# A change to a kernel

A Trainium2 kernel in raw Bass. Each change is traced through the code before it is run; then its result is given, and at the end why.

## The inputs

From the reference program:

~~~python
D_MODEL = 1024
BATCH = 1
SEQ = 256
DEPTH = 2
EXPAND = 2
WIDTH = EXPAND * D_MODEL
HEAD_DIM = 128
A_HEADS = WIDTH // HEAD_DIM
B_HEADS = WIDTH // HEAD_DIM
N_A = DEPTH // 2
N_B = DEPTH - N_A
CHUNK = 64
Q_BLOCK = 128
EPS = 1e-6
HEAD_DIM_2 = 64
A_HEADS_2 = 8
A_KV_HEADS = 2
A_WIDTH = A_HEADS_2 * HEAD_DIM_2
A_KV_WIDTH = A_KV_HEADS * HEAD_DIM_2
IDX_HEADS = 4
IDX_DIM = 64
IDX_SCALE = (IDX_HEADS * IDX_DIM) ** -0.5
TOPK_MAX = 256
POOL_WINDOWS = (2, 4, 8, 16)
POOL_GROUP = 128
POOL_WIDTH = POOL_GROUP * len(POOL_WINDOWS)
EVEN_MIX_WIDTH = A_WIDTH + POOL_WIDTH
EVEN_IN_COLS = A_WIDTH + 2 * A_KV_WIDTH + IDX_HEADS * IDX_DIM + IDX_DIM + IDX_HEADS + POOL_WIDTH
C_HEADS = 16
C_WIDTH = C_HEADS * HEAD_DIM_2
D_FF = -(-8 * D_MODEL // (3 * 256)) * 256
N_EVEN = (DEPTH + 1) // 2
N_ODD = DEPTH // 2
_drawn_inputs = setup_inputs
def setup_inputs(seed=0):
    out = dict(first_inputs(seed))
    for name, value in second_inputs(seed + 1).items():
        if name != "x":
            out[name + "_2"] = value
    return out
def setup_inputs(seed=0):
    import zlib
    import numpy as np
    out = dict(_drawn_inputs(seed))
    spreads = {}
    factors = {'norm_g': 4.352,
     'a_onorm_g': 6.526,
     'kv_mod_b': 7.15,
     'kv_norm_g': 8.0,
     'kv_fb': 3.01,
     'k_norm_g': 8.0,
     'b_q_norm_g': 8.0,
     'ev_q_norm_g_2': 5.831,
     'ev_k_norm_g_2': 8.0,
     'norm_ffn_g_2': 5.614,
     'ev_pool_scale_2': 5.528}
    for name, (base, spread) in spreads.items():
        noise = np.random.default_rng([zlib.crc32(name.encode()), seed]).standard_normal(out[name].shape)
        drawn = base * np.exp(spread * noise) if base else spread * noise
        out[name] = __import__('jax').numpy.asarray(drawn.astype(out[name].dtype))
    for name, factor in factors.items():
        out[name] = (out[name] * factor).astype(out[name].dtype)
    return out
~~~

## The kernel

This version passes the check below. Parts that the changes do not touch are left out, as marked.

~~~python
from contextlib import ExitStack
import numpy as np
import concourse.bass as bass
from concourse import mybir
from concourse.alu_op_type import AluOpType as ALU
ACT = mybir.ActivationFunctionType
F32 = mybir.dt.float32
F32R = mybir.dt.float32r
I32 = mybir.dt.int32
X = mybir.AxisListType.X
P = 128
D = 1024
T = 256
NT = T // P
KD = D // P
W = 2048
HA = W // P
CHUNK = 64
NC = T // CHUNK
HALF = 512
# ... lines 21 to 31 left out
LOW = -3e38
NRAW = 3
PIECE = 2048
NSPLIT = 4
PART = PIECE // 2
ARRAY = 4096
# ... lines 38 to 75 left out
        out.extend((stage, e) for e in engines)
# ... lines 77 to 107 left out
def build(nc, a, const, mask, out):
    PIECES = weight_pieces()
    AT = {t: n for n, t in enumerate(PIECES)}
    UNITS = units()
    FIRST = {}
    for n, (s, _) in enumerate(UNITS):
        FIRST.setdefault(s, n)
    with ExitStack() as ctx:
        def sb(name, shape, dt=F32):
            return ctx.enter_context(nc.sbuf_tensor(name, shape, dt))
        def sem(name):
            return ctx.enter_context(nc.semaphore(name))
# ... lines 120 to 122 left out
        with nc.sbuf_tensor("act_f32", [P, 2, 16 * T], F32) as act_f32:
# ... lines 124 to 128 left out
        with nc.sbuf_tensor("big_rounded", [P, 5 * ARRAY], F32R) as big_r:
            pass
        big = sb("big", [P, 5, ARRAY])
# ... lines 132 to 139 left out
        with nc.sbuf_tensor("work_rounded", [P, 3584], F32R) as work_r:
            pass
        work = sb("work", [P, 3584])
        ident_r, ones_r, ones64_r, neg_after_r, neg_ones_r = (cst_r[:, n * P:(n + 1) * P] for n in range(5))
        ident, ones = ident_r.bitcast(F32), ones_r.bitcast(F32)
# ... lines 145 to 152 left out
        SELF, KV = 0, KD
        at = 0
        col = {}
        for vecs, base in ((VEC_A, 0), (VEC_B, 128)):
# ... lines 157 to 165 left out
        scale1, shift1 = small[:, 72:80], small[:, 80:88]
# ... lines 167 to 170 left out
        eps_t = small[:, 110:111]
# ... lines 172 to 179 left out
        ps = ctx.enter_context(nc.psum_tensor("ps", [P, 8, HALF], F32))
# ... lines 181 to 192 left out
        h_hi, h_lo, h_used = sem("h_hi_written"), sem("h_lo_written"), sem("keys_h_read")
# ... lines 194 to 200 left out
        unit_free = {"a": sem("unit_read_by_act"), "v": sem("unit_read_by_dve")}
# ... lines 202 to 218 left out
        for n, piece in enumerate(PIECES):
# ... lines 220 to 266 left out
        def wait_read(eng, stage, i):
            u = FIRST[stage] + i
            eng.wait_ge(unit_free[UNITS[u][1]], before(UNITS[u][1], u))
        half_use = {}
        unit_half = {}
        raw_use = {}
        for n, piece in enumerate(PIECES):
            if piece[0] == "mod":
                raw_use[n] = (mod_summed, 2 * piece[1] + piece[2] + 1)
            elif piece[0] != "pool_w":
# ... lines 277 to 283 left out
        S = {}
        def st(name):
            if name not in S:
                S[name] = sem(name)
# ... lines 288 to 294 stand in the diff
                     "ev_rel ev_relu ev_score_used ev_v_copied ev_v_turned "
                     "ev_mixed ev_scaled ev_pool_hi ev_pooled "
                     "ds_logits ds_max ds_exp ds_prob ds_turned ds_tcopied ds_o ds_out "
# ... lines 298 to 305 left out
        def piece_dma(n):
# ... lines 307 to 335 left out
            if kind in ("a_out", "b_out", "od_out"):
                w = {"a_out": "a_w_out", "b_out": "b_w_out", "od_out": "od_w_out_2"}[kind]
# ... lines 338 to 343 left out
        silu_g = grid(0)
        v_rows = [act_f32[:, t, KD * T:] for t in range(NT)]
        kst_sb = work[:, 0:512].rearrange("p (b t k) -> p b t k", b=2, t=2)
        att_sb = work[:, 512:1024].rearrange("p (b t c) -> p b t c", b=2, t=2)
# ... lines 348 to 354 stand in the diff
        kN, v2_rows, qN, silu_g2 = grid(0), big[:, 1, :].rearrange("p (t n) -> p t n", t=NT), grid(2), grid(3)
        h_sq = work[:, 0:1024].rearrange("p (b n) -> p b n", b=2)
        h_r = work[:, 1024:2048].rearrange("p (b n) -> p b n", b=2)
        f_a, f_b = work[0:HA, 2048:2048 + T], work[0:HA, 2304:2304 + T]
        neg_f = work[0:HA, 2688:2688 + T]
        lg = big[:, 4, 0:2 * S3].rearrange("p (b n) -> p b n", b=2)
        prob = big[:, 4, 768:768 + 3 * S3].rearrange("p (b n) -> p b n", b=3)
        probT = work[:, 2048:2048 + 2 * S3].rearrange("p (b n) -> p b n", b=2)
        evq = big[:, 0, 0:1024].rearrange("p (c t) -> p c t", c=4)
        evk = big[:, 0, 1024:1536].rearrange("p (g t) -> p g t", g=2)
        evqi = big[:, 0, 1536:2048].rearrange("p (c t) -> p c t", c=2)
        evki = big[:, 0, 2048:2304]
        evv = big[:, 0, 2304:2560].rearrange("p (t d) -> p t d", t=2)
        ev_w_rows, ev_v_rows = big[0:4, 0, 2560:2816], big[:, 0, 2816:3072]
        PAD = 16
        u_pad = big[:, 1, 0:4 * (PAD + T)].rearrange("p (g t) -> p g t", g=4)
        run_a = big[:, 1, 1088:1088 + PAD + T]
        run_b = big[:, 1, 1360:1360 + PAD + T]
# ... lines 373 to 414 left out
        def _(pool):
# ... lines 416 to 430 left out
            def split_output(i, full, done, freed, chunk):
                pool.wait_ge(done, i + 1)
                pool.tensor_copy(act_hi[:, chunk, :], full).then_inc(st("out_hi"), 1)
                outs[0] += 1
                pool.wait_ge(st("out_hi"), outs[0])
# ... lines 436 to 443 stand in the diff
                pair = slice(2 * u, 2 * u + 2)
                wait_read(pool, "norm1", u)
                pool.tensor_copy(act_hi[:, pair, :], h_self[:, pair, :]).then_inc(self_hi, 1)
                pool.wait_ge(self_hi, u + 1)
                pool.tensor_tensor(act_lo[:, pair, :], h_self[:, pair, :], act_hi[:, pair, :].bitcast(F32),
                                   ALU.subtract).then_inc(self_lo, 1)
            for h in range(HA):
                if h == KD:
                    pool.wait_ge(unit_ready, FIRST["q"] + 8)
                split_output(h, o_full[:, h % 2, :], st("fx_out"), st("fx_split"), fox_chunk(h))
            def link(ins):
                then("pool", pool, ins)
# ... lines 456 to 460 left out
            for g in range(4):
# ... lines 462 to 471 left out
                pool.tensor_tensor(mixed[:, g, :], mixed[:, g, :], u[:, PAD:], ALU.subtract).then_inc(st("ev_mixed"), 1)
# ... lines 473 to 475 left out
            pool.tensor_scalar(far_r, causal[:, 0:P], -1.0, FAR, ALU.is_ge, ALU.mult).then_inc(st("sb_far"), 1)
# ... lines 477 to 487 left out
        def _(pe):
            unit = [0]
            def open_unit(stage):
                u = unit[0]
                assert UNITS[u][0] == stage, (u, UNITS[u], stage)
                if u >= 4:
                    pe.wait_ge(unit_free[UNITS[u - 4][1]], before(UNITS[u - 4][1], u - 4))
# ... lines 495 to 515 left out
            def fresh_features(dsts, halves, base, j, one_bank):
                if j < 2:
                    lo_sem, count, lag = h_lo, 4 * j, 6
                else:
                    lo_sem, count, lag = unit_free["v"], before("v", FIRST[f"norm{j}"]) - 1, 2
# ... lines 521 to 540 left out
            def features(dst, s, base):
                wh, wl = by_k(half_flat(w_hi, s)), by_k(half_flat(w_lo, s))
                for k in range(KD):
                    pe.matmul(dst, wh[:, k, :], act_hi[:, base + k, :], start=(k == 0), stop=False)
                    pe.matmul(dst, wh[:, k, :], act_lo[:, base + k, :], start=False, stop=False)
                wait_lo(s)
                for k in range(KD):
                    ins = pe.matmul(dst, wl[:, k, :], act_hi[:, base + k, :], start=False, stop=(k == KD - 1))
                return ins
            def project_features(stage, kind, base, fresh=None):
                bank = open_unit(stage)
                s = next_half(kind)
                if fresh is not None:
                    s2 = next_half(kind)
                    close_unit(fresh_features((bank[:, 0:T], bank[:, T:2 * T]), (s, s2), base, fresh, True), s2)
                    used(s)
                    used(s2)
                    return
                used(s, features(bank[:, 0:T], s, base))
# ... lines 560 to 568 stand in the diff
                    place = HALVES[s][1]
                    wh = by_k(w_hi[:, place * PART:(place + 2) * PART])
                    wl = by_k(w_lo[:, place * PART:(place + 2) * PART])
                    out_cols = slice(piece * T, (piece + 1) * T)
                    for t in range(NT):
                        dst, tok = banks[t][:, out_cols], slice(t * P, (t + 1) * P)
                        for k in range(KD):
                            pe.matmul(dst, act_hi[:, base + k, tok], wh[:, k, :], start=(k == 0), stop=False)
                            pe.matmul(dst, act_lo[:, base + k, tok], wh[:, k, :], start=False, stop=False)
                        if t == 0:
                            wait_lo(s2)
                        for k in range(KD):
                            ins = pe.matmul(dst, act_hi[:, base + k, tok], wl[:, k, :], start=False, stop=(k == KD - 1))
                        if piece == 1:
                            ins.then_inc(unit_ready, 1)
                            unit_half[unit[0] - 2 + t] = s2
                    if piece == 0:
                        used(s, ins)
                        half_use[s2] = half_use[s]
                    else:
                        used(s)
                        used(s2)
            def out_half(kind, chunk, first, last):
                s = next_half(kind)
                wh, wl = half_flat(w_hi, s), half_flat(w_lo, s)
                parts = [(y_bank(y_count[0] // 4, t, n), slice(t * P, (t + 1) * P), slice(n * HALF, (n + 1) * HALF))
                         for t in range(NT) for n in range(2)]
                if last:
                    wait_lo(s)
                for group in ([[p] for p in parts] if last else [parts]):
                    for dst, tok, cols_ in group:
                        pe.matmul(dst, act_hi[:, chunk, tok], wh[:, cols_], start=first, stop=False)
                        pe.matmul(dst, act_lo[:, chunk, tok], wh[:, cols_], start=False, stop=False)
                    if not last:
                        wait_lo(s)
                    for dst, tok, cols_ in group:
                        ins = pe.matmul(dst, act_hi[:, chunk, tok], wl[:, cols_], start=False, stop=last)
                        if last:
                            ins.then_inc(y_ready, 1)
                if last:
                    y_count[0] += 4
                    half_use[s] = (y_ready, y_count[0])
                else:
                    used(s, ins)
                return s
            def out_last_two(kind, chunks):
                halves = [next_half(kind) for _ in chunks]
                wait_lo(halves[-1])
                for p in range(4):
                    dst, tok = y_bank(y_count[0] // 4, p // 2, p % 2), slice(p // 2 * P, (p // 2 + 1) * P)
                    cols_ = slice(p % 2 * HALF, (p % 2 + 1) * HALF)
                    for s, chunk in zip(halves, chunks):
                        wh, wl = half_flat(w_hi, s), half_flat(w_lo, s)
                        pe.matmul(dst, act_hi[:, chunk, tok], wh[:, cols_], start=False, stop=False)
                        pe.matmul(dst, act_lo[:, chunk, tok], wh[:, cols_], start=False, stop=False)
                        ins = pe.matmul(dst, act_hi[:, chunk, tok], wl[:, cols_], start=False, stop=(s == halves[-1]))
                    ins.then_inc(y_ready, 1)
                y_count[0] += 4
                for s in halves:
                    half_use[s] = (y_ready, y_count[0])
                return halves[-1]
# ... lines 630 to 640 left out
            def out_project(kind, chunks, base, ready):
                for k in range(chunks):
                    ready(k)
                    if k < chunks - 2:
                        out_half(kind, base + k, k == 0, False)
                out_last_two(kind, (base + chunks - 2, base + chunks - 1))
# ... lines 647 to 675 left out
            pe.transpose(ps[:, 5, 0:KD], c_row, ident[0:KD, 0:KD]).then_inc(c_turned, 1)
# ... lines 677 to 689 left out
            for n in range(32):
# ... lines 691 to 696 left out
                if n == 4:
                    pe.wait_ge(rows_b_in, 16 * (len(VEC_B) + 4))
                    pe.transpose(ps[:, 4, P:2 * P], vec_rows[1], ident).then_inc(rows_turned, 1)
            def keys_turned(h):
                pe.wait_ge(st("kin_ready"), 2 * (h + 1))
                if h >= 2:
                    pe.wait_ge(st("kst_copied"), h - 1)
# ... lines 704 to 707 left out
            def scores(h):
                wait_read(pe, "a_q", h // 2)
                if h >= 2:
                    pe.wait_ge(st("att_masked"), h - 1)
                for t in range(NT):
                    sl = slice(t * P, (t + 1) * P)
                    ins = pe.matmul(ps[:, 4 + h % 2, sl], k_in[:, h, sl], q_dec[:, h, sl], start=True, stop=True)
                ins.then_inc(st("att_ready"), 1)
            def states(h, chunks):
                if chunks[0] == 0:
                    pe.wait_ge(st("kst_copied"), h + 1)
# ... lines 719 to 722 left out
                for n in chunks:
                    rows = slice(CHUNK * (n % 2), CHUNK * (n % 2) + CHUNK)
                    ins = pe.matmul(ps[:, h % 2, n * P:(n + 1) * P], kst_sb[rows, h % 2, n // 2, :],
                                    v_rows[n // 2][rows, h * P:(h + 1) * P], start=True, stop=True)
                ins.then_inc(st("even_states") if chunks[0] == 0 else st("state_ready"), 1)
            def outputs(h):
                pe.wait_ge(st("att_masked"), h + 1)
# ... lines 730 to 735 stand in the diff
                              start=True, stop=False)
                    for n in range(max(1, 2 * t), 2 * t + 2):
                        sl = slice(n * CHUNK, (n + 1) * CHUNK)
                        ins = pe.matmul(bank[:, sl], state[:, h % 2, n - 1, :], q_dec[:, h, sl],
# ... lines 740 to 747 stand in the diff
            pe.wait_ge(mod_read, 14)
            for i in range(HA + 3):
                if i < HA:
                    keys_turned(i)
                    scores(i)
                if 1 <= i <= HA:
                    states(i - 1, (0, 2))
                if 2 <= i <= HA + 1:
                    outputs(i - 2)
                if 1 <= i <= HA:
# ... lines 758 to 765 stand in the diff
                if 8 <= count < 16:
                    pe.wait_ge(st("hrstd_ready"), count)
                elif count >= 2:
                    pe.wait_ge(st("hrstd_ready"), count - 1)
                pe.matmul(square_bank(count), mat, h_sq[:, count % 2, :], start=True, stop=True)\
                    .then_inc(st("hssq_ready"), 1)
            pe.wait_ge(x_done, 4)
            for n in range(8):
                project_features("k", "kv", KV, 1 if n == 0 else None)
                if n >= 1:
                    head_square_sums(ones, n - 1)
# ... lines 777 to 785 stand in the diff
            used(s)
            pe.wait_ge(self_lo, 4)
            for n in range(8):
                project_features("g", "b_in", SELF)
            def fox_logits(h):
# ... lines 791 to 797 left out
                bank = ps[:, 5, :]
# ... lines 799 to 826 left out
            for i in range(HA + 5):
# ... lines 828 to 841 left out
                elif i < HA + 2:
                    spare = (unit[0] - 1) % 4
                    if i == HA:
                        wait_read(pe, "q", 6)
                        pe.wait_ge(unit_free["a"], before("a", unit[0] - 1))
# ... lines 847 to 952 left out
            def ev_out_chunk(c):
                if c == 4:
                    pe.wait_ge(unit_free["a"], before("a", unit[0] - 1))
                    pe.wait_ge(unit_free["v"], before("v", unit[0] - 1))
# ... lines 957 to 1058 left out
            def dense_half(i):
# ... lines 1060 to 1067 left out
                elif i < 19:
                    if i == 12:
                        pe.wait_ge(unit_free["a"], before("a", unit[0] - 1))
                        pe.wait_ge(unit_free["v"], before("v", unit[0] - 1))
# ... lines 1072 to 1106 left out
        def _(act):
            def link(ins):
                then("act", act, ins)
            split = [0]
            def advance(upto):
                while split[0] <= min(upto, len(HALVES) - 1):
                    s = split[0]
                    n = HALVES[s][0]
                    wait_loaded(act, n)
                    for r in (s, s + 1) if isinstance(HALVES[s][3], tuple) and HALVES[s][3][1] == 0 else (s,):
                        if previous_in(r) is not None:
                            act.wait_ge(*half_use[previous_in(r)])
                    act.activation(half_view(w_hi, s), HALVES[s][2], ACT.Copy).then_inc(hi_done, 1)
                    split[0] += 1
# ... lines 1121 to 1125 left out
            def ln_exp_tables():
                act.preload_act_table_set("natural_log_exp_and_others")
            def norm(j, base, scale, shift=None):
                ln_exp_tables()
                for t in range(NT):
                    for n in range(2):
# ... lines 1132 to 1136 left out
                        link(act.activation(square_out[:, sl], x[:, t, sl], ACT.Square, accum_out=ssum[:, n:n + 1]))
                        if n == 0:
                            link(act.activation(mean_eps, ssum[:, 0:1], ACT.Identity, scale=1.0 / D, bias=eps_t))
                    link(act.activation(rstd[:, t:t + 1], ssum[:, 1:2], ACT.Ln, scale=1.0 / D, bias=mean_eps))
                    act.activation(rstd[:, t:t + 1], rstd[:, t:t + 1], ACT.Exp, scale=-0.5).then_inc(rstd_done, 1)
                if j == 0:
                    advance(1)
                    act.wait_ge(mod_read, 4)
                for u in range(4):
                    act.wait_ge(unit_ready, FIRST[f"norm{j}"] + u + 1)
# ... lines 1147 to 1152 stand in the diff
                                      bias=0.0 if shift is None else shift[:, k:k + 1])
            act.wait_ge(c_turned, 1)
            act.activation(silu_c, ps[:, 5, 0:KD], ACT.Silu).then_inc(silu_c_ready, 1)
            norm(0, SELF, scale0, shift0)
            for u in range(8):
# ... lines 1158 to 1161 left out
                act.activation(k_in0[:, sl, :], bank.rearrange("p (h t) -> p h t", h=2), ACT.Sigmoid, scale=-1.0)\
                    .then_inc(unit_free["a"], 1)
            act.wait_ge(cols_ready, 2)
            link(act.activation(lb, lb_tmp, ACT.Sigmoid))
            link(act.activation(one_m_lb, lb_tmp, ACT.Sigmoid, scale=-1.0))
            act.wait_ge(st("sig_ready"), 8)
            ln_exp_tables()
            def logs(g):
                for h in range(4 * g, 4 * g + 4):
                    act.activation(fz_b[:, h, :], fz_b[:, h, :], ACT.Ln, scale=one_m_lb[:, h:h + 1],
                                   bias=lb[:, h:h + 1]).then_inc(st("ln_ready"), 1)
            def exps(g):
# ... lines 1174 to 1176 left out
                act.activation(k_in[:, sl, :], fz_b[:, sl, :], ACT.Exp, scale=-1.0).then_inc(st("exp_ready"), 1)
# ... lines 1178 to 1180 left out
            for g in range(4):
# ... lines 1182 to 1186 left out
                for u in (2 * g, 2 * g + 1):
                    bank = unit_of("a_i", u)
                    act.activation(v_rows[u % 2][:, (u // 2) * HALF:(u // 2 + 1) * HALF], bank, ACT.Copy)\
                        .then_inc(unit_free["a"], 1)
                if g >= 1:
                    exps(g - 1)
            for u in range(8):
                advance(unit_half[FIRST["a_q"] + u] + NSPLIT - 1)
                if u == 1:
                    exps(3)
            for u in range(8):
                bank = unit_of("a_g", u)
                if u == 0:
# ... lines 1200 to 1213 stand in the diff
                    act.wait_ge(st("kst_turned"), i + 1)
                    if i >= 2:
                        act.wait_ge(st("state_ready"), i - 1)
                    act.activation(kst_sb[:, i % 2, :, :], ps[:, 6 + i % 2, 0:T].rearrange(
                        "p (t k) -> p t k", t=2), ACT.Copy).then_inc(st("kst_copied"), 1)
                if 2 <= i < HA + 2:
# ... lines 1220 to 1235 stand in the diff
            def square_unit(stage, i):
                n = count[0]
                bank = unit_of(stage, i)
                if n >= 2:
                    act.wait_ge(st("hssq_ready"), n - 1)
                act.activation(h_sq[:, n % 2, :], bank, ACT.Square).then_inc(st("hsq_ready"), 1)
                count[0] += 1
            def scale_unit(n, size):
                act.wait_ge(st("hssq_ready"), n + 1)
                if n >= 2:
                    wait_read(act, *normed_units[n - 2])
                link(act.activation(h_r[:, n % 2, :], square_bank(n), ACT.Ln, scale=1.0 / size, bias=eps_t))
                act.activation(h_r[:, n % 2, :], h_r[:, n % 2, :], ACT.Exp, scale=-0.5).then_inc(st("hrstd_ready"), 1)
            for i in range(8):
# ... lines 1250 to 1261 stand in the diff
            link(act.activation(f_a, bank[0:HA, 0:T], ACT.Abs, bias=forget_b))
            link(act.activation(f_a, f_a, ACT.Exp, scale=-1.0))
            act.activation(f_a, f_a, ACT.Ln, bias=1.0).then_inc(st("f_ln"), 1)
            for u in range(8):
                bank = unit_of("g", u)
                act.activation(silu_g2[:, 2 * u:2 * u + 2, :], bank.rearrange("p (h t) -> p h t", h=2), ACT.Silu)\
                    .then_inc(unit_free["a"], 1)
            ln_exp_tables()
            advance(unit_half[FIRST["g"] + 7] + NSPLIT - 1)
            for i in range(HA + 5):
                if i >= 2 and i % 2 == 0 and i <= 16:
                    square_unit("q", (i - 2) // 2)
                if i >= 3 and i % 2 == 1 and i <= 17:
                    scale_unit(8 + (i - 3) // 2, P)
                if i >= 5:
# ... lines 1277 to 1280 left out
                    act.activation(probT[:, h % 2, :], ps[:, 6, 0:S3], ACT.Copy).then_inc(st("fx_tcopied"), 1)
                if 4 <= i < HA + 4:
# ... lines 1283 to 1286 left out
                    for t, q in enumerate((Q0, Q1)):
                        c = 2 * (h % 2) + t
                        ins = act.activation(prob[:, h % 3, q], lg[:, h % 2, q], ACT.Exp,
                                             bias=row_neg[:, c:c + 1], accum_out=row_sum[:, c:c + 1])
# ... lines 1291 to 1295 left out
            act.activation(evqi, bank.rearrange("p (c t) -> p c t", c=2), ACT.Copy).then_inc(unit_free["a"], 1)
            bank = unit_of("ev_i", 1)
            act.activation(evki, bank[:, 0:T], ACT.Copy)
            act.activation(ev_w_rows, bank[0:4, T:2 * T], ACT.Copy, scale=float((HIDX * HD2) ** -0.5))\
                .then_inc(unit_free["a"], 1)
            for h in range(HIDX):
# ... lines 1302 to 1306 left out
                act.activation(relu_s[:, h % 2, :], ps[:, 4 + h, 0:S3], ACT.Relu).then_inc(st("ev_relu"), 1)
            for u in range(2):
                bank = unit_of("ev_u", u)
                act.activation(u_pad[:, 2 * u:2 * u + 2, PAD:], bank.rearrange("p (g t) -> p g t", g=2), ACT.Copy)\
                    .then_inc(unit_free["a"], 1)
# ... lines 1312 to 1320 left out
            act.activation(evv, bank[:, T:2 * T].rearrange("p (t d) -> p t d", t=2), ACT.Copy)\
                .then_inc(unit_free["a"], 1)
            for pair in range(2):
                bank = unit_of("ev_pool", pair)
                for g in (2 * pair, 2 * pair + 1):
                    ins = act.activation(pooled[:, g, :], bank[:, (g % 2) * T:(g % 2 + 1) * T], ACT.Copy,
                                         scale=col["ev_pool_scale_2"][:, g:g + 1])
                ins.then_inc(unit_free["a"], 1)
            def ds_exps(p):
# ... lines 1330 to 1332 left out
                for e in range(2):
                    for t, q in enumerate((Q0, Q1)):
                        c = 2 * e + t
                        ins = act.activation(ds_prob[:, p % 2, e, q], ds_lg[:, e, q], ACT.Exp,
                                             bias=ds_neg[:, p % 2, c:c + 1], accum_out=ds_sum[:, p % 2, c:c + 1])
# ... lines 1338 to 1344 left out
            def ds_take_out(p):
# ... lines 1346 to 1349 left out
                act.activation(o_full[HD2:P, p % 2, :], ds_bank(p, 1)[HD2:P, 0:T], ACT.Copy).then_inc(st("ds_out"), 1)
# ... lines 1351 to 1379 left out
            def take_queries(u):
                bank = unit_of(f"od_q{u}", 0)
                act.activation(odq[:, 2 * u:2 * u + 2, :], bank.rearrange("p (h t) -> p h t", h=2), ACT.Copy,
                               scale=float(HD2 ** -0.5)).then_inc(unit_free["a"], 1)
            take_queries(0)
            for u in (0, 2):
                bank = unit_of("od_v", u)
                act.activation(odv[:, 0, (u // 2) * HALF:(u // 2 + 1) * HALF], bank, ACT.Copy)\
                    .then_inc(unit_free["a"], 1)
            last_v = unit_half[FIRST["od_v"] + 3]
            for p in range(HO // 2 + 1):
# ... lines 1391 to 1399 left out
                if p < HO // 2:
                    act.wait_ge(st("sb_z"), p + 1)
                    for h in (2 * p, 2 * p + 1):
# ... lines 1403 to 1407 left out
                        act.activation(sb_ln_t[e], sb_ln_t[e], ACT.Ln, bias=1.0).then_inc(st("sb_ln"), 1)
# ... lines 1409 to 1414 left out
        def _(dve):
            def link(ins):
                then("dve", dve, ins)
            split, piece_at = [0], [8]
            def advance(upto):
                while split[0] <= min(upto, len(HALVES) - 1):
                    s = split[0]
                    while piece_at[0] < HALVES[s][0]:
                        piece = PIECES[piece_at[0]]
                        piece_at[0] += 1
                        if piece[0] == "mod":
                            mod_sum(piece[1], piece[2])
                            if piece[2] == 1 and piece[1] not in (4, 14):
                                mod_take(piece[1] - 1)
                    dve.wait_ge(hi_done, s + 1)
                    dve.tensor_tensor(half_view(w_lo, s), HALVES[s][2], half_view(w_hi, s).bitcast(F32),
                                      ALU.subtract).then_inc(lo_done, 1)
                    split[0] += 1
# ... lines 1433 to 1437 left out
            def rstd_diagonal(j, t):
                dve.wait_ge(rstd_done, 2 * j + t + 1)
                dve.tensor_scalar(diag[:, t, :], ident, rstd[:, t:t + 1], None, ALU.mult).then_inc(diag_done, 1)
            def norm(j, base, scale, shift):
                for u in range(4):
# ... lines 1443 to 1446 left out
                    if shift is None:
# ... lines 1448 to 1452 left out
                        ins.then_inc(unit_free["v"], 1)
# ... lines 1454 to 1461 left out
                    dve.tensor_tensor(act_lo[:, base + 2 * u:base + 2 * u + 2, :],
                                      h_full[:, b, :].rearrange("p (k t) -> p k t", k=2),
                                      act_hi[:, base + 2 * u:base + 2 * u + 2, :].bitcast(F32),
                                      ALU.subtract).then_inc(h_lo, 1)
# ... lines 1466 to 1505 left out
            def mod_take(m):
# ... lines 1507 to 1513 left out
                dst, c, bias, b, gain = dest[m]
                if gain is None:
                    dve.tensor_tensor(dst[:, c:c + 4], bank[:, 0:4], bias[:, b:b + 4], ALU.add).then_inc(mod_read, 1)
                else:
                    link(dve.scalar_tensor_tensor(out=mod_tmp, in0=bank[:, 0:4], scalar=1.0, in1=bias[:, b:b + 4],
                                                  op0=ALU.add, op1=ALU.add))
                    dve.tensor_tensor(dst[:, c:c + 4], mod_tmp, gain, ALU.mult).then_inc(mod_read, 1)
# ... lines 1521 to 1526 left out
            dve.tensor_copy(cols[:, 0:ROWS_A], ps[:, 4, 0:ROWS_A]).then_inc(cols_ready, 1)
# ... lines 1528 to 1550 left out
            def scans(g):
# ... lines 1552 to 1559 left out
                dve.tensor_tensor(dst, part[:, :, CHUNK - 1:CHUNK].to_broadcast([P, 4 * NC, CHUNK]), part,
                                  ALU.subtract).then_inc(st("spread_ready"), 1)
            def decayed_keys(g):
# ... lines 1563 to 1566 left out
                for h in range(4 * g, 4 * g + 4):
                    for k in (k_in, k_st):
                        dve.scalar_tensor_tensor(out=k[:, h, :], in0=k_in0[:, h, :], scalar=one_m_lb[:, h:h + 1],
                                                 in1=k[:, h, :], op0=ALU.mult, op1=ALU.mult)\
                            .then_inc(st("kin_ready"), 1)
            scans(0)
            for g in range(4):
                e = unit_half[FIRST["a_i"] + 2 * g + 1]
# ... lines 1575 to 1580 left out
            for u in range(8):
                if u in (3, 5):
                    decayed_keys((u + 1) // 2)
                bank = unit_of("a_q", u)
# ... lines 1585 to 1606 stand in the diff
                        dve.wait_ge(st("o_ready"), i - 1)
                    dve.copy_predicated(att_sb[:, i % 2, :, :], att_mask[:, :, :],
                                        ps[:, 4 + i % 2, 0:T].rearrange("p (t c) -> p t c", t=2))\
                        .then_inc(st("att_masked"), 1)
                if 1 <= i < HA + 1:
# ... lines 1612 to 1615 left out
                    link(dve.tensor_copy(state[:, h % 2, 0, :], ps[:, h % 2, 0:P]))
                    for n in range(1, NC - 1):
                        ins = dve.scalar_tensor_tensor(out=state[:, h % 2, n, :], in0=state[:, h % 2, n - 1, :],
                                                       scalar=dl[:, h, n:n + 1], in1=ps[:, h % 2, n * P:(n + 1) * P],
                                                       op0=ALU.mult, op1=ALU.add)
# ... lines 1621 to 1626 left out
            def normed(stage, i, n, dst, gain):
# ... lines 1628 to 1633 left out
                dve.scalar_tensor_tensor(out=dst, in0=bank.rearrange("p (h t) -> p h t", h=2), scalar=gain,
                                         in1=h_r[:, n % 2, :].rearrange("p (h t) -> p h t", h=2),
                                         op0=ALU.mult, op1=ALU.mult).then_inc(unit_free["v"], 1)
# ... lines 1637 to 1643 left out
            dve.nop().then_inc(unit_free["v"], 1)
# ... lines 1645 to 1652 left out
            last_g = unit_half[FIRST["g"] + 7]
            for u in range(8):
                advance(unit_half[FIRST["g"] + u] + NSPLIT - 1)
            dve.wait_ge(unit_free["a"], before("a", FIRST["g"] + 7))
            def softmax_heads(pre, heads, bias, output):
                for i in range(heads + 4):
                    if i < heads:
# ... lines 1660 to 1663 left out
                        for t, q in enumerate((Q0, Q1)):
                            ins = dve.tensor_tensor_reduce(out=lg[:, i % 2, q], in0=ps[:, 4 + i % 2, q], in1=bias[:, q],
                                                           scale=1.0, scalar=LOW, op0=ALU.add, op1=ALU.max,
# ... lines 1667 to 1687 left out
            for i in range(HA + 6):
                if i >= 6:
                    fox_out(i - 6)
                if 4 <= i < HA + 4:
# ... lines 1692 to 1696 left out
                    for t, q in enumerate((Q0, Q1)):
                        ins = dve.tensor_tensor_reduce(out=lg[:, h % 2, q], in0=ps[:, 5, q], in1=causal[:, q],
                                                       scale=1.0, scalar=LOW, op0=ALU.add, op1=ALU.max,
# ... lines 1700 to 1705 left out
                if i >= 3 and i % 2 == 1 and i <= 17:
# ... lines 1707 to 1709 left out
                    dve.scalar_tensor_tensor(
                        out=qN[:, 2 * n:2 * n + 2, :], in0=bank.rearrange("p (h t) -> p h t", h=2), scalar=q_gain,
                        in1=h_r[:, n % 2, :].rearrange("p (h t) -> p h t", h=2), op0=ALU.mult, op1=ALU.mult)\
                        .then_inc(unit_free["v"], 1)
# ... lines 1714 to 1769 left out
            def ds_maxima(p):
                dve.wait_ge(st("ds_logits"), p + 1)
                for e in range(2):
                    for t, q in enumerate((Q0, Q1)):
                        c = 2 * e + t
                        ins = dve.tensor_tensor_reduce(out=ds_lg[:, e, q], in0=ds_bank(p, e)[:, q], in1=ev_bias_t[:, q],
                                                       scale=1.0, scalar=LOW, op0=ALU.add, op1=ALU.max,
# ... lines 1777 to 1813 left out
            def feed_forward(layer):
                for c in range(FC):
# ... lines 1816 to 1818 left out
                    dve.tensor_tensor(g, bank[:, T:2 * T], silu_a[:, c % 2, :], ALU.mult).then_inc(st("g_full"), 1)
# ... lines 1820 to 1824 left out
                    dve.tensor_tensor(act_lo[:, 8 + c % 8, :], g, act_hi[:, 8 + c % 8, :].bitcast(F32), ALU.subtract)\
                        .then_inc(unit_free["v"], 1)
            norm(3, SELF, col["norm_ffn_g_2"][:, 0:8], None)
# ... lines 1828 to 1830 left out
            norm(4, SELF, col["norm_mix_g_2"][:, 8:16], None)
            def take_keys(u):
                bank = unit_of(f"od_k{u}", 0)
                dve.tensor_copy(odk[:, 2 * u:2 * u + 2, :], bank.rearrange("p (h t) -> p h t", h=2))\
                    .then_inc(unit_free["v"], 1)
            take_keys(0)
            for u in (1, 3):
                bank = unit_of("od_v", u)
# ... lines 1839 to 1845 stand in the diff
                    dve.wait_ge(st("sb_o"), c + 1)
                    if c >= 2:
                        dve.wait_ge(st("sb_split"), c - 1)
                    dve.tensor_copy(o_full[0:HD2, c % 2, :], sb_bank(2 * c)[0:HD2, 0:T])
                    dve.tensor_copy(o_full[HD2:P, c % 2, :], sb_bank(2 * c + 1)[HD2:P, 0:T]).then_inc(st("sb_out"), 1)
                if p < HO // 2:
                    advance(last_v + NSPLIT + 2 * p - 1)
                    for h in (2 * p, 2 * p + 1):
                        e = h % 2
                        dve.wait_ge(st("sb_ln"), h + 1)
                        if p >= 1:
                            dve.wait_ge(st("sb_log"), h - 1)
                        dve.scalar_tensor_tensor(out=sb_brk[e], in0=sb_bank(h)[:, 0:S3], scalar=0.0, in1=sb_ln_t[e],
# ... lines 1859 to 1864 stand in the diff
            norm(5, SELF, col["norm_ffn_g_2"][:, 8:16], None)
            feed_forward(1)
            advance(len(HALVES))
            add_y(5, False)
def shape_constants():
    p = np.arange(P)
    ident = np.eye(P)
    ones = np.ones((P, P))
# ... lines 1873 to 1879 left out
    const = np.concatenate([ident, ones, ones64, neg_after, -ones, causal, go, count], axis=1).astype(np.float32)
# ... lines 1881 to 1903 left out
~~~

## The check

Each version is built for the chip and then run in the instruction-level simulator with its race detector on. The run must end, and the outputs must be finite and agree with the reference within bounds. A version can fail by a data race, a semaphore race, a deadlock, NaN or inf, wrong values, a read of memory that it has not written, or a refusal by the build. The simulator fills memory that was never written with NaN and refuses most reads of bytes that still belong to an earlier tile.

## Change 1, to the kernel above

~~~diff
--- before.py
+++ after.py
@@ -288,7 +288,7 @@
             return S[name]
         for name in ("sig_ready ln_ready scan_ready exp_ready spread_ready spread_exp kin_ready "
                      "out_hi ot_split fx_split ds_split sb_split kst_turned kst_copied att_ready att_masked even_states state_ready state_saved o_ready "
-                     "osq_ready ossq_ready orstd_ready o_used ot_ready "
+                     "osq_ready osq_hi osq_lo ossq_ready ossq_read orstd_ready o_used ot_ready "
                      "hsq_ready hssq_ready hrstd_ready "
                      "f_min f_ln nf_ready "
                      "fx_logits fx_max fx_exp fx_prob fx_turned fx_tcopied fx_o fx_out "
@@ -348,7 +348,9 @@
         state = work[:, 1024:1792].rearrange("p (b n v) -> p b n v", b=2, n=3)
         o_sq = work[:, 1792:2304].rearrange("p (b t) -> p b t", b=2)
         o_r = work[:, 2304:2816].rearrange("p (b t) -> p b t", b=2)
-        o_tmp = work[:, 2816:3072]
+        o_tmp = big[:, 1, 0:512].rearrange("p (b t) -> p b t", b=2)
+        o_sq_hi = big_r[:, ARRAY + 512:ARRAY + 1024].rearrange("p (b t) -> p b t", b=2)
+        o_sq_lo = big_r[:, ARRAY + 1024:ARRAY + 1536].rearrange("p (b t) -> p b t", b=2)
         o_full = work[:, 3072:3584].rearrange("p (b t) -> p b t", b=2)
         h_full = work[:, 2560:3584].rearrange("p (b n) -> p b n", b=2)
         h_self = big[:, 4, NT * D:].rearrange("p (k t) -> p k t", k=KD)
@@ -436,8 +438,16 @@
                 pool.tensor_tensor(act_lo[:, chunk, :], full, act_hi[:, chunk, :].bitcast(F32), ALU.subtract)\
                     .then_inc(freed, 1)
             outs = [0]
-            for h in range(HA):
-                split_output(h, o_full[:, h % 2, :], st("ot_ready"), st("ot_split"), h)
+            for i in range(HA + 2):
+                if i < HA:
+                    pool.wait_ge(st("osq_hi"), i + 1)
+                    if i >= 2:
+                        pool.wait_ge(st("ossq_ready"), i - 1)
+                    pool.tensor_tensor(o_sq_lo[:, i % 2, :], o_sq[:, i % 2, :], o_sq_hi[:, i % 2, :].bitcast(F32),
+                                       ALU.subtract).then_inc(st("osq_lo"), 1)
+                if i >= 2:
+                    h = i - 2
+                    split_output(h, o_full[:, h % 2, :], st("ot_ready"), st("ot_split"), h)
             pool.wait_ge(x_done, 4)
             pool.dma_start(gate[:, :], a["mod_b"][1:2, 2 * D:3 * D].to_broadcast([P, D])).then_inc(gate_b_in, 16)
             for u in range(4):
@@ -560,9 +570,11 @@
                 s = next_half(kind)
                 close_unit(features(bank[:, T:2 * T], s, base), s)
                 used(s)
-            def project_tokens(stage, kind, base):
+            def project_tokens(stage, kind, base, between=None):
                 banks = [open_unit(stage) for _ in range(NT)]
                 for piece in range(2):
+                    if piece == 1 and between is not None:
+                        between()
                     s = next_half(kind)
                     s2 = next_half(kind)
                     assert HALVES[s][1] % 2 == 0
@@ -730,6 +742,7 @@
                 pe.wait_ge(st("state_saved"), h + 1)
                 if h >= 2:
                     pe.wait_ge(st("o_used"), h - 1)
+                    pe.wait_ge(st("ossq_read"), h - 1)
                 bank = ps[:, 2 + h % 2, :]
                 for t in range(NT):
                     pe.matmul(bank[:, t * P:(t + 1) * P], v_rows[t][:, h * P:(h + 1) * P], att_sb[:, h % 2, t, :],
@@ -740,8 +753,9 @@
                                         start=False, stop=(n == 2 * t + 1))
                 ins.then_inc(st("o_ready"), 1)
             def square_sums(h):
-                pe.wait_ge(st("osq_ready"), h + 1)
-                pe.matmul(ps[:, 2 + h % 2, T:2 * T], ones, o_sq[:, h % 2, :], start=True, stop=True)\
+                pe.wait_ge(st("osq_lo"), h + 1)
+                pe.matmul(ps[:, 2 + h % 2, T:2 * T], ones_r, o_sq_hi[:, h % 2, :], start=True, stop=False)
+                pe.matmul(ps[:, 2 + h % 2, T:2 * T], ones_r, o_sq_lo[:, h % 2, :], start=False, stop=True)\
                     .then_inc(st("ossq_ready"), 1)
             pe.wait_ge(unit_free["a"], before("a", unit[0] - 1))
             pe.wait_ge(unit_free["v"], before("v", unit[0] - 1))
@@ -758,8 +772,17 @@
                     states(i - 1, (1,))
                 if i >= 3:
                     square_sums(i - 3)
-            pe.wait_ge(st("o_used"), HA)
-            out_project("a_out", HA, 0, lambda k: pe.wait_ge(st("ot_split"), k + 1))
+                if i >= HA:
+                    if i == HA:
+                        pe.wait_ge(st("att_masked"), HA)
+                        pe.wait_ge(st("kst_copied"), HA)
+                    pe.wait_ge(st("ot_split"), i - HA + 1)
+                    out_half("a_out", i - HA, i == HA, False)
+            for k in range(3, HA - 2):
+                pe.wait_ge(st("ot_split"), k + 1)
+                out_half("a_out", k, False, False)
+            pe.wait_ge(st("ot_split"), HA)
+            out_last_two("a_out", (HA - 2, HA - 1))
             norm(1)
             def head_square_sums(mat, count):
                 pe.wait_ge(st("hsq_ready"), count + 1)
@@ -777,9 +800,7 @@
                 for m in mod_end.get(("kv", n), ()):
                     mod_columns(m)
             for n in range(4):
-                project_tokens("v", "kv", KV)
-                if n == 0:
-                    head_square_sums(ones, 7)
+                project_tokens("v", "kv", KV, (lambda: head_square_sums(ones, 7)) if n == 0 else None)
             bank = open_unit("forget")
             s = next_half("forget")
             close_unit(features(bank[:, 0:T], s, KV), s)
@@ -1147,6 +1168,14 @@
                     for k in (2 * u, 2 * u + 1):
                         ins = scaled(act_hi[:, base + k, :], j, k, scale, shift)
                     ins.then_inc(h_hi, 1)
+                    if j == 1 and u >= 1:
+                        self_features(u - 1)
+                if j == 1:
+                    self_features(3)
+            def self_features(u):
+                act.wait_ge(h_used, u + 1)
+                scaled(h_self[:, 2 * u, :], 1, 2 * u, scale1, shift1)
+                scaled(h_self[:, 2 * u + 1, :], 1, 2 * u + 1, scale1, shift1).then_inc(unit_free["a"], 1)
             def scaled(dst, j, k, scale, shift):
                 bank = unit_bank(FIRST[f"norm{j}"] + k // 2)
                 return act.activation(dst, bank[:, (k % 2) * T:(k % 2 + 1) * T], ACT.Identity, scale=scale[:, k:k + 1],
@@ -1200,14 +1229,15 @@
                     act.wait_ge(st("kin_ready"), 2 * HA)
                 act.activation(silu_g[:, 2 * u:2 * u + 2, :], bank.rearrange("p (h t) -> p h t", h=2), ACT.Silu)\
                     .then_inc(unit_free["a"], 1)
-            ln_exp_tables()
-            advance(unit_half[FIRST["a_g"] + 7] + NSPLIT)
+            last_g = unit_half[FIRST["a_g"] + 7]
+            advance(last_g + NSPLIT - 1)
             def o_scale(h):
                 act.wait_ge(st("ossq_ready"), h + 1)
                 if h >= 2:
-                    act.wait_ge(st("o_used"), h - 1)
-                link(act.activation(o_r[:, h % 2, :], ps[:, 2 + h % 2, T:2 * T], ACT.Ln,
-                                    scale=1.0 / P, bias=eps_t))
+                    act.wait_ge(st("ot_ready"), h - 1)
+                act.activation(o_r[:, h % 2, :], ps[:, 2 + h % 2, T:2 * T], ACT.Ln,
+                               scale=1.0 / P, bias=eps_t).then_inc(st("ossq_read"), 1)
+                act.wait_ge(st("ossq_read"), h + 1)
                 act.activation(o_r[:, h % 2, :], o_r[:, h % 2, :], ACT.Exp, scale=-0.5).then_inc(st("orstd_ready"), 1)
             for i in range(HA + 4):
                 if i < HA:
@@ -1220,16 +1250,18 @@
                     h = i - 2
                     act.wait_ge(st("o_ready"), h + 1)
                     if h >= 2:
+                        act.wait_ge(st("osq_lo"), h - 1)
                         act.wait_ge(st("ossq_ready"), h - 1)
-                    act.activation(o_sq[:, h % 2, :], ps[:, 2 + h % 2, 0:T], ACT.Square).then_inc(st("osq_ready"), 1)
+                    act.activation(o_sq[:, h % 2, :], ps[:, 2 + h % 2, 0:T], ACT.Square)
+                    act.activation(o_sq_hi[:, h % 2, :], ps[:, 2 + h % 2, 0:T], ACT.Square).then_inc(st("osq_hi"), 1)
+                if i == 2:
+                    ln_exp_tables()
                 if 3 <= i < HA + 3:
                     o_scale(i - 3)
+                if i >= HA + 1:
+                    advance(last_g + NSPLIT + i - HA - 1)
             advance(first_half[AT[("kv", 0)]] + 1)
             norm(1, KV, scale_kv, shift_kv)
-            for u in range(4):
-                act.wait_ge(h_used, u + 1)
-                scaled(h_self[:, 2 * u, :], 1, 2 * u, scale1, shift1)
-                scaled(h_self[:, 2 * u + 1, :], 1, 2 * u + 1, scale1, shift1).then_inc(unit_free["a"], 1)
             count = [0]
             normed_units = [("k", i) for i in range(8)] + [("q", i) for i in range(8)] + [
                 ("ev_q0", 0), ("ev_q1", 0), ("ev_k", 0)]
@@ -1250,12 +1282,12 @@
                 square_unit("k", i)
                 if i >= 1:
                     scale_unit(i - 1, P)
+            advance(unit_half[FIRST["v"]])
+            scale_unit(7, P)
             for u in range(8):
                 bank = unit_of("v", u)
                 act.activation(v2_rows[:, u % 2, (u // 2) * HALF:(u // 2 + 1) * HALF], bank, ACT.Copy)\
                     .then_inc(unit_free["a"], 1)
-                if u == 1:
-                    scale_unit(7, P)
             bank = unit_of("forget", 0)
             act.wait_ge(fb_in, 16)
             act.wait_ge(st("f_min"), 1)
@@ -1585,22 +1617,30 @@
                 sl = slice(2 * u, 2 * u + 2)
                 dve.tensor_tensor(q_dec[:, sl, :], bank.rearrange("p (h t) -> p h t", h=2), q_dec[:, sl, :], ALU.mult)\
                     .then_inc(unit_free["v"], 1)
-            advance(unit_half[FIRST["a_g"] + 7] + NSPLIT - 1)
+            last_ag = unit_half[FIRST["a_g"] + 7]
+            advance(last_ag + NSPLIT - 1)
             mod_take(13)
             dve.wait_ge(unit_free["a"], before("a", FIRST["a_g"] + 7))
+            def gated(h):
+                dve.wait_ge(st("osq_hi"), h + 1)
+                dve.scalar_tensor_tensor(out=o_tmp[:, h % 2, :], in0=ps[:, 2 + h % 2, 0:T],
+                                         scalar=col["a_onorm_g"][:, h:h + 1], in1=silu_g[:, h, :],
+                                         op0=ALU.mult, op1=ALU.mult).then_inc(st("o_used"), 1)
             def o_out(h):
                 dve.wait_ge(st("orstd_ready"), h + 1)
-                if h >= 1:
-                    dve.wait_ge(st("ot_ready"), h)
-                dve.scalar_tensor_tensor(out=o_tmp, in0=ps[:, 2 + h % 2, 0:T], scalar=col["a_onorm_g"][:, h:h + 1],
-                                         in1=o_r[:, h % 2, :], op0=ALU.mult, op1=ALU.mult).then_inc(st("o_used"), 1)
                 dve.wait_ge(st("o_used"), h + 1)
                 if h >= 2:
                     dve.wait_ge(st("ot_split"), h - 1)
-                dve.tensor_tensor(o_full[:, h % 2, :], o_tmp, silu_g[:, h, :], ALU.mult).then_inc(st("ot_ready"), 1)
+                dve.tensor_tensor(o_full[:, h % 2, :], o_tmp[:, h % 2, :], o_r[:, h % 2, :], ALU.mult)\
+                    .then_inc(st("ot_ready"), 1)
+            dve.wait_ge(st("kin_ready"), 2 * HA)
             for i in range(HA + 4):
+                if 3 <= i < HA + 3:
+                    gated(i - 3)
                 if i >= 4:
                     o_out(i - 4)
+                if i >= HA + 2:
+                    advance(last_ag + NSPLIT + i - HA - 2)
                 if i < HA:
                     dve.wait_ge(st("att_ready"), i + 1)
                     if i >= 2:
@@ -1839,7 +1879,7 @@
                 dve.tensor_copy(odv[:, 1, (u // 2) * HALF:(u // 2 + 1) * HALF], bank).then_inc(unit_free["v"], 1)
             last_v = unit_half[FIRST["od_v"] + 3]
             for p in range(HO // 2 + 2):
-                if p % 2 == 0 and 0 < p <= 6:
+                if p % 2 == 0 and 0 < p < 6:
                     take_keys(p // 2)
                 if p >= 2:
                     c = p - 2
@@ -1859,6 +1899,8 @@
                                                  op0=ALU.max, op1=ALU.add)
                         dve.scalar_tensor_tensor(out=sb_brk_hi[e], in0=sb_bank(h)[:, 0:S3], scalar=0.0, in1=sb_ln_t[e],
                                                  op0=ALU.max, op1=ALU.add).then_inc(st("sb_soft"), 1)
+                        if h == 10:
+                            take_keys(3)
                     advance(last_v + NSPLIT + 2 * p)
             advance(first_half[AT[("w1", 1, 0)]] + 1)
             add_y(4, False)
~~~

### Trace

1. Hunks, in order.
 - Semaphores: adds `osq_hi`, `osq_lo`, `ossq_read`.
 - Views: `o_tmp` moves to `big[:, 1, 0:512]` with two slots; `o_sq_hi` and `o_sq_lo` are F32R at columns 512:1024 and 1024:1536 of array 1.
 - Pool: makes `o_sq_lo`, then runs `split_output` two trips later.
 - `project_tokens`: gains a `between` call.
 - `outputs`: adds a wait on `ossq_read`.
 - `square_sums`: two F32R matmuls into `ps[:, 2 + h % 2, T:2T]`.
 - PE head loop: the first three `a_out` halves run inside it; the `o_used` wait goes.
 - ACT `norm`: `self_features` moves inside for `j == 1`.
 - ACT head loop: new `o_scale` waits, two squares per head, later table load, spread `advance`.
 - ACT v section: `scale_unit(7)` moves before the v copies.
 - DVE head loop: `gated(h)` split out of `o_out`, plus `advance` calls.
 - DVE last layer: `take_keys(3)` moves to p = 5, after h = 10.

2. New names and addresses. `big_r` is `[P, 5 * ARRAY]`, so `ARRAY + 512` is `big[:, 1, 512]` and `ARRAY + 1536` ends well inside array 1. No space is added. `o_tmp` takes 0:512, so the three views are disjoint. What array 1 held before is in left-out lines. DVE waits `kin_ready` to 32 before its loop, and ACT waited for the same value at `u == 0` of the gates. Those waits cover the decayed-key work, but the alias itself cannot be confirmed. The later owner `v2_rows` is written only after norm 1.

3. Split slots. ACT writes `o_sq` and then `o_sq_hi`, with the increment on the second. The Trainium skill ("PSUM — Partial Sum Buffer") describes ScalarE's queue as strict FIFO. The same page ties an engine-attached increment to that instruction's completion. For h = 0, Pool waits `osq_hi >= 1`. For h = 2, ACT waits `osq_lo >= 1` (Pool has read slot 0 of both) and `ossq_ready >= 1` (PE has read the slot). Pool at i = 2 waits `ossq_ready >= 1` before rewriting lo slot 0. At h = 15 the values are 14, 14 and 14. The slots close.

4. Arithmetic. The hi part is the F32R rounding of the square, the lo part is the remainder, and the ones matrix is exact. The second matmul has `start=False` directly after the `start=True` one in the same columns, and PE issues no other matmul between them. The sum is right.

5. `o_r` and `o_tmp`. `o_scale(2)` waits `ot_ready >= 1`, which DVE raises after reading `o_r` slot 0. `gated(2)` runs at DVE trip 5, after `o_out(0)` at trip 4. That pair is on one queue, and `o_out(0)` waits only on earlier work. The Vector page says an output hazard keeps the next op from starting until the pipe is empty. `o_out(h)` waits `o_used >= h + 1` before reading `o_tmp`. No cross-engine write touches it.

6. PSUM banks 2 and 3. The square and the new `gated` both read `ps[:, 2 + h % 2, 0:T]`. `gated(h)` waits only `osq_hi >= h + 1`, so it follows ACT's reads. `square_sums(h)` waits `osq_lo >= h + 1` and writes `ps[:, 2 + h % 2, T:2 * T]`. A bank is 512 fp32, so 0:256 and 256:512 are the same bank. Does anything order the DVE read against the PE write?
 Take h = 0. ACT raises `osq_hi` to 1. DVE at trip 3 may start reading bank 2. Pool, released by the same increment, forms lo and raises `osq_lo` to 1. PE at trip 3 then writes bank 2.
 PE's earlier work in trip 3 includes `scores(3)`, which waits `att_masked >= 2` (DVE trip 1), and `outputs(1)`, which waits `state_saved >= 2` (at most DVE trip 2). Neither covers `gated(0)`, the first DVE work of trip 3.
 In the other direction, `gated(0)` has no wait on `ossq_ready`.

7. Same place, middle and last trips. At h = 8, PE trip 11 runs `outputs(9)`, which waits `o_used >= 8`. That covers `gated(7)` and not `gated(8)`. At h = 15, PE trip 18 has no outputs at all; its `ot_split >= 3` follows `square_sums(15)`. The `ossq_read` and `o_used` waits protect the rewrite by `outputs(h + 2)`, not this pair. The old text waited `orstd_ready` before DVE touched the bank, so its read came after both the PE write and the ACT read. That wait was lost with the split.
 ACT's `Ln` on columns T:2T can also meet `gated(h)`'s read: `ossq_ready` does not involve DVE.

8. What the overlap means. The skill's PSUM page says two engines in one bank and quadrant at once raise a collision even at disjoint columns, with reads against reads included. All four quadrants are used by both. So disjoint columns do not close the suspicion. The passing code elsewhere keeps such pairs apart: for example, `feed_forward` reads T:2T with `silu_a` as an operand. The pair remains unordered.

9. Progress of the head loop. DVE trip i waits `osq_hi >= i - 2`, from ACT trip i - 1, fed by PE `outputs(i - 3)`, which needs DVE only through trip i - 2. Pool at i waits `osq_hi >= i + 1`, then splits head i - 2. PE trip 16 waits `ot_split >= 1`, long available. No cycle appears here.

10. Weights. Both engines have split halves to `last_g + 4 - 1` before the loop, covering the three `a_out` halves used at PE trips 16, 17 and 18. ACT trip 17 prepares `last_g + 4`, and trip 18 prepares `last_g + 5`, which needs an earlier half used at PE trip 16. DVE trips 18 and 19 follow the matching `hi_done`. PE waits `att_masked >= 16` and `kst_copied >= 16` before opening the y accumulation, so banks 4 to 7 are released if y lies there; `y_bank` is left out. This closes as far as printed.

11. `self_features`. At u = 1, ACT waits `h_used >= 1` before it produces `h_hi` for units 2 and 3. If PE raises `h_used` only after low products delayed by its lag of 6, this could block. The increment is in left-out lines, so no finding rests on it. Writing `h_self` earlier still follows the norm's dependence on finished output banks.

12. Others. `between` runs `head_square_sums(ones, 7)` after piece 0, and ACT calls `scale_unit(7)` before taking v banks. PE does not need those v reads to reach the sums, though `square_bank` is left out. `take_keys(3)` moves after `sb_soft` for h = 10; where PE produces `od_k3` is left out, so the place stays open.

13. Weighing. The firm printed fault is the missing order between DVE `gated(h)` on 0:T and PE `square_sums(h)` on T:2T of one bank, first possible at h = 0. Timing may keep one pair apart, since Pool's subtraction delays PE, but no semaphore does, and sixteen heads repeat it. The unseen `h_used` increment leaves a lesser chance of a deadlock. The forecast is a PSUM bank conflict reported as a data race.

Verdict before the run: it fails with a data race (chance of passing: 40 in 100).

### Result

The version failed with a data race.

~~~text
PsumBankConflict: PSUM bank conflict (core 0): PE WRITE(ps) and the earlier DVE READ(ps) both use PSUM bank 2, partitions 0-31, and nothing orders them: the earlier instruction is DVE instruction #294 and engine PE is only synchronized with DVE instructions through #293.
Prior Instruction I-13147 : DVE TensorScalarPtr wait:S[osq_hi]>=1 out=[dt.float32@big_set+4096:[[20480, 128], [1, 256]]] in=[dt.float32@ps_set+1024:[[4096, 128], [1, 256]], dt.float32@cols_set+160:[[256, 128], [1, 1]], dt.float32@big_set:[[20480, 128], [1, 256]]] op0=AluOpType.mult reverse0=False op1=AluOpType.mult reverse1=False apply_transpose=False is_tensor_scalar_addr=False is_scalar_tensor_tensor=True is_tensor_tensor_scan=False negate_second_output=False  update:S[o_used]++1
Current Instruction I-2250 :  PE Matmult wait:S[osq_lo]>=1 out=[dt.float32@ps_set+1280:[[4096, 128], [1, 256]]] in=[dt.float32r@big_rounded_set+4608:[[20480, 128], [1, 256]], dt.float32r@cst_matrices_set+128:[[640, 128], [1, 128]]] start_tensor_calc=True stop_tensor_calc=False tile_size=(128, 128) tile_position=(0, 0) 
~~~

## Trying a fix

Step 6 found this fault. DVE #294 is `gated(0)`, reading `ps_set+1024` after `osq_hi>=1`; the PE matmul writing `ps_set+1280` waits only `osq_lo>=1`. Both lie in bank 2, and PE knows DVE through #293. PE must wait for `o_used`, which also orders ACT's `Ln`.

~~~diff
--- before.py
+++ after.py
@@ -755,4 +755,5 @@
             def square_sums(h):
                 pe.wait_ge(st("osq_lo"), h + 1)
+                pe.wait_ge(st("o_used"), h + 1)
                 pe.matmul(ps[:, 2 + h % 2, T:2 * T], ones_r, o_sq_hi[:, h % 2, :], start=True, stop=False)
                 pe.matmul(ps[:, 2 + h % 2, T:2 * T], ones_r, o_sq_lo[:, h % 2, :], start=False, stop=True)\
@@ -1624,4 +1625,6 @@
             def gated(h):
                 dve.wait_ge(st("osq_hi"), h + 1)
+                if h >= 2:
+                    dve.wait_ge(st("ot_ready"), h - 1)
                 dve.scalar_tensor_tensor(out=o_tmp[:, h % 2, :], in0=ps[:, 2 + h % 2, 0:T],
                                          scalar=col["a_onorm_g"][:, h:h + 1], in1=silu_g[:, h, :],
~~~

`square_sums(h)` now follows the DVE read, and `Ln` follows through `ossq_ready`. `gated(h)` opens DVE trip h + 3 and needs PE only through trip h + 2, so no cycle appears. The `ot_ready` wait restores the old guard on rewriting `o_tmp`; `o_out(h - 2)` has already been issued. No space is added. The main risk is a hidden fault in the moved `self_features`, `take_keys(3)` or weight splits, whose partners are left out. Chance of passing: 77 in 100.

The patched version passed the check.

The run confirms that the order is complete in the simulator; the patched version was not run on a chip. The `o_used` wait cures the fault: `square_sums(h)` can no longer overlap `gated(h)`'s read, and that read still runs ahead of the sums as the change wanted. "PE must wait for `o_used`" is too strong: by the printed lines `gated(h)` could wait for `ossq_read` to h + 1 instead, behind the sums and the `Ln`; no run tried this. The `ot_ready` wait does not order the reported pair, and it is not proven needed, since no run had the `o_used` wait without it.

## Why change 1 failed

The deciding rule is in the Trainium skill's page "PSUM — Partial Sum Buffer": two engines in one bank and quadrant at once collide, even at disjoint columns. On a chip the overlap can return wrong data and status 1004, so this is not only the checker's objection.

Before the change, `o_out` waited for `orstd_ready` before it touched the bank. That count follows both the PE sums and the ACT `Ln`.

The trace in hindsight. Steps 6 to 8 decided it, with the right pair and first head.

Step 5 takes only half of what the Vector page says about the output hazard. The page adds that an op that is not held starts earlier, and that the DRAIN is no visibility fence, so the hazard alone does not show that `o_out(0)` has finished when `gated(2)` starts. The old code waited `ot_ready` to h before rewriting `o_tmp`. The change dropped this, and the patch puts it back as h - 1 for two slots.

The pass of the patched version settles, in the simulator, the doubts on `h_used` in step 11, `y_bank` in step 10, and `square_bank` and `take_keys(3)` in step 12. All of these, and the array 1 alias in step 2, rested on left-out lines.

To carry over. When a PSUM access is moved out of a chain that used to order it, list every other engine's access to the same bank and quadrant, other columns included, and find what orders each with the moved access. When a scratch tile gains slots, check what still orders the reuse of each slot.
